# A change to a kernel

A Trainium2 kernel in raw Bass. Each change is traced through the code before it is run; then its result is given, and at the end why.

## The inputs

From the reference program:

~~~python
D_MODEL = 1024
BATCH = 1
SEQ = 256
DEPTH = 2
N_HEADS = 16
HEAD_DIM = D_MODEL // N_HEADS
D_FF = 4 * D_MODEL
N_MIXERS = 2
N_A_LAYERS = (DEPTH + 1) // 2
N_B_LAYERS = DEPTH // 2
NUM_BUCKETS = 32
MAX_DISTANCE = 128
MOBA_BLOCK = 256
MOBA_TOPK = 3
MOBA_Q_CHUNK = 64
DSA_Q_LORA = 256
DSA_KV_LORA = 256
IDX_HEADS = 8
IDX_DIM = 64
DSA_TOPK_MAX = 256
DSA_Q_CHUNK = 128
DSA_IN_DIM = DSA_Q_LORA + DSA_KV_LORA + IDX_DIM + IDX_HEADS
EPS = 1e-6
NEG = -1e30
N_CONV_LAYERS = DEPTH // 2
N_ATTN_LAYERS = DEPTH - N_CONV_LAYERS
CONV_WIDTH = 3
HEAD_DIM_2 = 64
N_HEADS_2 = D_MODEL // HEAD_DIM_2
BRANCHES = ((128, 1), (512, 4), (2048, 16))
N_BRANCHES = len(BRANCHES)
Q_WIDTH = N_BRANCHES * N_HEADS_2 * HEAD_DIM_2
D_FF_2 = -(-8 * D_MODEL // (3 * 256)) * 256
ROPE_THETA = 10000.0
RMS_EPS = 1e-6
NEG_INF = -1e30
_drawn_inputs = setup_inputs
def setup_inputs(seed=0):
    out = dict(first_inputs(seed))
    for name, value in second_inputs(seed + 1).items():
        if name != "x":
            out[name + "_2"] = value
    return out
def setup_inputs(seed=0):
    import zlib
    import numpy as np
    out = dict(_drawn_inputs(seed))
    spreads = {}
    factors = {}
    for name, (base, spread) in spreads.items():
        noise = np.random.default_rng([zlib.crc32(name.encode()), seed]).standard_normal(out[name].shape)
        drawn = base * np.exp(spread * noise) if base else spread * noise
        out[name] = __import__('jax').numpy.asarray(drawn.astype(out[name].dtype))
    for name, factor in factors.items():
        out[name] = (out[name] * factor).astype(out[name].dtype)
    return out
~~~

## The kernel

This version passes the check below. Parts that the changes do not touch are left out, as marked.

~~~python
from contextlib import ExitStack
import numpy as np
import concourse.bass as bass
from concourse import mybir
F32 = mybir.dt.float32
F32R = mybir.dt.float32r
I32 = mybir.dt.int32
ALU = mybir.AluOpType
ACT = mybir.ActivationFunctionType
AX = mybir.AxisListType
P = 128
SEQ = 256
QT = SEQ // P
D = 1024
KT = D // P
HEADS = 16
DH = 64
# ... lines 18 to 26 left out
BRANCHES = ((128, 1), (512, 4), (2048, 16))
NB = len(BRANCHES)
QW = NB * HEADS * DH
EPS = 1e-6
NEG = -1e30
# ... lines 32 to 34 left out
CAUSAL = P + SEQ
# ... lines 36 to 95 left out
        self.eng, self.sem, self.n = eng, sem, 0
# ... lines 97 to 100 left out
GAINS = ["ln_attn_0", "ln_mlp_0", "ln_attn_1", "ln_mlp_1", "final", "mix_pre_0", "mix_post_0", "ffn_pre_0",
         "ffn_post_0", "kv", "mix_pre_1", "mix_post_1", "ffn_pre_1", "ffn_post_1"]
GAIN_AT = {g: KT * n for n, g in enumerate(GAINS)}
LATENT_GAIN_AT = KT * len(GAINS)
CONV_AT = LATENT_GAIN_AT + 2 * (LORA // P)
GAIN_COLS = CONV_AT + KT * 3
C_MASK = 0
C_CAUSAL = C_MASK + NB * CAUSAL
C_IDENT = C_CAUSAL + CAUSAL
C_FREQ = C_IDENT + P
C_SIGN = C_FREQ + 1
CONST_COLS = C_SIGN + 1
def build(nc, stream, x_in, gains_in, table_in, pos_in, const_in, onehot_in, negmask_in, toeplitz, out):
    with ExitStack() as ctx:
# ... lines 115 to 122 left out
        def sem(name):
            return nc.alloc_semaphore(name)
# ... lines 125 to 128 left out
        ahi = sb("ahi", [P, KT, SEQ], F32R)
        alo = sb("alo", [P, KT, SEQ], F32R)
        region = place[0]
        place[0] += NB * KT * SEQ * 4 * 3
# ... lines 133 to 138 left out
        bias = at("bias", [P, HEADS, CAUSAL], F32, region + 3 * one)
        free1 = region + 3 * one + HEADS * CAUSAL * 4
# ... lines 141 to 148 left out
        q3 = at("q3", [P, NB * KT, SEQ], F32, region)
        k3 = at("k3", [P, NB * KT, SEQ], F32, region + NB * one)
        v3 = at("v3", [P, QT, QW], F32, region + 2 * NB * one)
# ... lines 152 to 154 left out
        clo = at("clo", [P, KT, SEQ], F32R, region + 4 * one)
        shared = place[0]
        place[0] += 3 * 2 * NB * SEQ * 4 + 2 * SEQ * 4
        y = at("y", [P, KT, SEQ], F32, shared)
        a2hi = at("a2hi", [P, KT, SEQ], F32R, shared)
        a2lo = at("a2lo", [P, KT, SEQ], F32R, shared + one)
        q_pair = at("q_pair", [P, 2, NB, SEQ], F32, shared)
        k_pair = at("k_pair", [P, 2, NB, SEQ], F32, shared + 2 * NB * SEQ * 4)
        v_pair = at("v_pair", [P, 2, NB * QT, P], F32, shared + 4 * NB * SEQ * 4)
        o_pair = at("o_pair", [P, 2, QT * P], F32, shared + 6 * NB * SEQ * 4)
        logits3 = sb("logits3", [P, 2, NB * CAUSAL])
        logits = at("logits", [P, 4, CAUSAL], F32, place[0] - 2 * NB * CAUSAL * 4)
        pt = sb("pt", [P, NB, CAUSAL])
        z = at("z", [P, 2, SEQ], F32, place[0] - NB * CAUSAL * 4)
        zz = at("zz", [P, 2, SEQ], F32, place[0] - NB * CAUSAL * 4 + 2048)
        ssum = at("ssum", [P, 2, SEQ], F32, place[0] - 2 * NB * CAUSAL * 4)
        std = at("std", [P, 2, SEQ], F32, place[0] - 2 * NB * CAUSAL * 4 + 2048)
        sq = at("sq", [P, 4, SEQ], F32, place[0] - 3 * NB * CAUSAL * 4)
        masks3 = sb("masks3", [P, NB, CAUSAL])
        causal = sb("causal", [P, CAUSAL])
        consts = sb("consts", [P, CONST_COLS - C_IDENT])
        gains = sb("gains", [P, GAIN_COLS])
        rstd = sb("rstd", [P, 2, SEQ])
        rcol = sb("rcol", [P, QT])
        cos_r = sb("cos_r", [P, SEQ])
        sin_r = sb("sin_r", [P, SEQ])
        cos_t = sb("cos_t", [P, SEQ])
        sin_t = sb("sin_t", [P, SEQ])
        ones = sb("ones", [P, P])
        eps = sb("eps", [P, 1])
        w_idx = sb("w_idx", [P, QT, IDX_HEADS])
        neg_max = sb("neg_max", [P, 4, QT])
        row_sum = sb("row_sum", [P, 4, QT])
        inv_sum = sb("inv_sum", [P, 4, QT])
        best = sb("best", [P, QT, 8])
        assert place[0] <= nc.sbuf_usable_end, place[0] - nc.sbuf_usable_end
        onehot = at("onehot", [BUCKETS, CAUSAL], F32, shared)
        table = at("table", [BUCKETS, HEADS], F32, shared + 2048)
        negmask = at("negmask", [HEADS, CAUSAL], F32, shared + 4096)
        by_dist = at("by_dist", [HEADS, CAUSAL], F32, shared + 6144)
        pos_i = at("pos_i", [P, SEQ], I32, shared + 8192)
        angle = at("angle", [P, SEQ], F32, shared + 9216)
        turns = at("turns", [P, SEQ], F32, shared + 10240)
        shifted = at("shifted", [P, SEQ], F32, shared + 11264)
        ident = consts[:, 0:P]
        bank = nc.alloc_psum_tensor("bank", [P, 8, 512], F32)
        S_BANKS, PT_BANKS, O_BANKS = (0, 1, 2, 3), (4, 5), (6, 7)
        STAT = 7
        raw_landed = [sem(f"raw_landed{n}") for n in range(RAW_SLOTS)]
        hi_split = sem("hi_split")
        lo_split = sem("lo_split")
# ... lines 206 to 212 stand in the diff
        dist_stored = sem("dist_stored")
        bias_landed = sem("bias_landed")
        ones_set = sem("ones_set")
        dist_ready = sem("dist_ready")
        dist_done = sem("dist_done")
        act_hi = sem("act_hi")
        op_ready = sem("op_ready")
        squares = sem("squares")
        sums = sem("sums")
        totals = sem("totals")
        roots = sem("roots")
        rstd_ready = sem("rstd_ready")
        col_ready = sem("col_ready")
        rcol_ready = sem("rcol_ready")
        dve_step = sem("dve_step")
        act_step = sem("act_step")
        h_ready = sem("h_ready")
        e_ready = sem("e_ready")
        scaled = sem("scaled")
        y_ready = sem("y_ready")
        yhi_ready = sem("yhi_ready")
        gate_ready = sem("gate_ready")
        tap_ready = sem("tap_ready")
        conv_ready = sem("conv_ready")
        rot_ready = sem("rot_ready")
        rope_cos = sem("rope_cos")
        rope_sin = sem("rope_sin")
        angles = sem("angles")
        sines = sem("sines")
        x_ready = sem("x_ready")
        qk_staged = sem("qk_staged")
        v_staged = sem("v_staged")
        topped = sem("topped")
        topmask_ready = sem("topmask_ready")
        s_ready = sem("s_ready")
        l_ready = sem("l_ready")
        m_ready = sem("m_ready")
        p_ready = sem("p_ready")
        i_ready = sem("i_ready")
        t_ready = sem("t_ready")
        tc_ready = sem("tc_ready")
        o_ready = sem("o_ready")
        on_ready = sem("on_ready")
        ot_ready = sem("ot_ready")
        ohi_ready = sem("ohi_ready")
        idx_ready = sem("idx_ready")
        idx_relu = sem("idx_relu")
        idx_used = sem("idx_used")
        stored = sem("stored")
        def chunk_slot(stage, u):
            return (stage.base + u) % SPLIT_SLOTS
        def lin_bank(stage, local):
            return (stage.bank_base + local) % LIN_BANKS
        def local_bank(stage, i, u):
            return (i * 2 + u // 4) if stage.quartered else i * stage.unroll + u
        def static_bank(stage, u):
            return lin_bank(stage, u // 4 if stage.quartered else u)
        AHEAD = {False: 3, True: 2}
        def in_steps(eng, step, steps, first=8):
            for u in range(first):
                step(0, u)
            with eng.Fori(0, 2) as i:
                for u in range(first, first + 4):
                    step(i, u)
            for u in range(first + 8, steps):
                step(0, u)
# ... lines 279 to 285 stand in the diff
                    g = stage.base + u
                    s = g % RAW_SLOTS
                    c = i * stage.unroll + stage.base + u
                    if g >= RAW_SLOTS:
                        sp.wait_ge(lo_split, i * stage.unroll + (g - RAW_SLOTS + 1))
                    sp.dma_start(raw[:, s, 0:width], stream[c, :, 0:width]).then_inc(raw_landed[s], 16)
                if stage.base == 0:
                    for u in range(4):
                        load(0, u)
                    for u in range(4, stage.chunks):
                        load(0, u)
                else:
                    in_loop(sp, stage, load)
            for j in range(KT // 2):
                sp.wait_ge(x_ready, 4 * (KT // 2) + j + 1)
                sp.dma_start(out[:, 2 * j:2 * j + 2, :], x[:, 2 * j:2 * j + 2, :]).then_inc(stored, 16)
            sp.wait_ge(stored, 16 * (KT // 2))
        @block.tensor
        def _(pe):
            n_stat = [0]
            n_sums = [0]
            def fmm(out_ap, stat, mov, first, last):
                return nc.tensor.matmul(out_ap, stat, mov, start=first, stop=last, skip_group_check=True)
            def features(b, slot, col, a_hi, a_lo, k0, nk, first, last, waits=None, together=1):
                for k in range(nk):
                    if waits is not None and k % together == 0:
                        pe.wait_ge(op_ready, waits + k // together + 1)
                    for n in range(2):
                        c = col(k, n)
                        o = bank[:, b, n * SEQ:(n + 1) * SEQ]
                        w_h, w_l = whi[:, slot, c:c + P], wlo[:, slot, c:c + P]
                        fmm(o, w_h, a_hi[:, k0 + k, :], first and k == 0 and n == 0, False)
                        fmm(o, w_h, a_lo[:, k0 + k, :], False, False)
                        ins = fmm(o, w_l, a_hi[:, k0 + k, :], False, last and k == nk - 1)
                return ins
            def tokens(b, slot, col, width, k0, nk, out_width=SEQ):
                for k in range(nk):
                    c = col(k)
                    for t in range(QT):
                        o = bank[:, b, t * out_width:t * out_width + width]
                        rows = slice(t * P, (t + 1) * P)
                        w_h, w_l = whi[:, slot, c:c + width], wlo[:, slot, c:c + width]
                        fmm(o, ahi[:, k0 + k, rows], w_h, k == 0 and t == 0, False)
                        fmm(o, alo[:, k0 + k, rows], w_h, False, False)
                        ins = fmm(o, ahi[:, k0 + k, rows], w_l, False, k == nk - 1)
                return ins
            def weights_ready(stage, i, u):
                pe.wait_ge(lo_split, i * stage.unroll + (stage.base + u + 1))
            def bank_free(stage, i, local):
                j = stage.bank_base + local
                if j >= LIN_BANKS:
                    per = 2 if stage.quartered else stage.unroll
                    pe.wait_ge(bank_read, i * per + (j - LIN_BANKS + 1))
            def product(stage, operand_base, operand=(ahi, alo), together=1, between=None):
# ... lines 340 to 361 left out
            def statistics():
# ... lines 363 to 365 left out
                for t in range(2):
                    ins = nc.tensor.matmul(bank[:, STAT, 0:SEQ], ones[:, :], ssum[:, t, :], start=(t == 0), stop=(t == 1))
                ins.then_inc(totals, 1)
            def latent_statistics():
# ... lines 370 to 372 left out
                nc.tensor.matmul(bank[:, STAT, :], ones[:, :], ssum[:, :, :].rearrange("p a t -> p (a t)"),
                                 start=True, stop=True).then_inc(totals, 1)
            def columns(source):
                pe.wait_ge(rstd_ready, n_stat[0])
                for t in range(QT):
                    ins = nc.tensor.matmul(bank[:, STAT, t:t + 1], rstd[0:1, source, t * P:(t + 1) * P], ones[0:1, 0:1],
                                           start=(t == 0), stop=(t == 1), skip_group_check=True)
                ins.then_inc(col_ready, 1)
            def attention(run, branches):
                base, wide = HEADS * run, branches > 1
# ... lines 383 to 385 left out
                def step(i, u):
                    h = u - ahead
                    if 0 <= h < HEADS:
# ... lines 389 to 392 left out
                        for g in range(branches):
                            b = pt_banks[g] if wide else pt_banks[h % 2]
                            src = logits3[:, h % 2, g * CAUSAL:(g + 1) * CAUSAL] if wide else logits[:, h % 4, :]
                            for c in range(3):
                                cols = slice(c * P, (c + 1) * P)
                                ins = nc.tensor.transpose(bank[:, b, cols], src[:, cols], ident)
                        ins.then_inc(t_ready, 1)
                    if u < HEADS:
                        slot, odd = (u // 2) % 2, u % 2
                        rows = slice(odd * DH, odd * DH + DH)
# ... lines 403 to 407 left out
                        for g in range(branches):
                            b = s_banks[g] if wide else s_banks[u % 4]
                            nc.tensor.matmul(bank[:, b, 0:P], q_pair[rows, slot, g, 0:P], k_pair[rows, slot, g, 0:P],
                                             start=True, stop=True, skip_group_check=True)
                            ins = nc.tensor.matmul(bank[:, b, P:CAUSAL], q_pair[rows, slot, g, P:SEQ],
                                                   k_pair[rows, slot, g, :], start=True, stop=True, skip_group_check=True)
                        ins.then_inc(s_ready, 1)
                    if 0 <= h < HEADS:
# ... lines 416 to 422 left out
                        for q in range(QT):
                            o = bank[:, b, q * P + odd * DH:q * P + odd * DH + DH]
# ... lines 425 to 432 left out
                    if h >= 2 and h % 2 == 0:
                        t = h // 2 - 1
                        pe.wait_ge(on_ready, i * 2 + (pairs + t + 1))
                        for q in range(QT):
                            ins = nc.tensor.transpose(bank[:, O_BANKS[t % 2], SEQ + q * P:SEQ + (q + 1) * P],
                                                      o_pair[:, t % 2, q * P:(q + 1) * P], ident)
                        ins.then_inc(ot_ready, 1)
                in_steps(pe, step, HEADS + ahead + 2)
            def bias_by_distance():
                pe.wait_ge(table_landed, 48)
                nc.tensor.matmul(bank[0:HEADS, 2, 0:CAUSAL], table[:, :], onehot[:, :], start=True, stop=True)\
                  .then_inc(dist_ready, 1)
            def low_rank():
                stage = BY_NAME["dsa_low"]
                j = 0
                for c in range(4):
                    weights_ready(stage, 0, c)
                    for pair in range(2 if c == 0 else 4):
# ... lines 451 to 456 left out
                        else:
                            ins = features(b, slot, lambda k, n: k * 1024 + pair * 256 + n * P, ahi, alo,
# ... lines 459 to 465 left out
            def index_scores():
                stage = BY_NAME["dsa_low"]
                pe.wait_ge(bank_read, stage.bank_base + 2)
                for h in range(IDX_HEADS):
                    rows = slice((h % 2) * DH, (h % 2) * DH + DH)
# ... lines 471 to 473 left out
                    nc.tensor.matmul(bank[:, b, 0:P], q_idx[rows, h // 2, 0:P], k_idx[rows, 0:P],
                                     start=True, stop=True, skip_group_check=True)
                    nc.tensor.matmul(bank[:, b, P:CAUSAL], q_idx[rows, h // 2, P:SEQ], k_idx[rows, :],
                                     start=True, stop=True, skip_group_check=True).then_inc(idx_ready, 1)
            def dsa_in():
                stage = BY_NAME["dsa_in"]
                for c in range(2):
                    weights_ready(stage, 0, c)
                    bank_free(stage, 0, c)
                    features(lin_bank(stage, c), chunk_slot(stage, c), lambda k, n: (2 * k + n) * P, ahi, alo, 0, KT,
# ... lines 484 to 489 left out
                for k in range(KT):
                    c = 2 * k * P
                    fmm(bank[:, b, 0:SEQ], whi[:, slot, c:c + P], ahi[:, k, :], k == 0, False)
                    fmm(bank[:, b, 0:SEQ], whi[:, slot, c:c + P], alo[:, k, :], False, False)
                    ins = fmm(bank[:, b, 0:SEQ], wlo[:, slot, c:c + P], ahi[:, k, :], False, k == KT - 1)
# ... lines 495 to 522 left out
            for n in range(2):
                if n == 1:
# ... lines 525 to 528 left out
                    attention(2, NB)
# ... lines 530 to 535 left out
        def _(act):
# ... lines 537 to 546 left out
            def first_split(g):
                act.wait_ge(raw_landed[g], 16)
                nc.scalar.activation(whi[:, g, :], raw[:, g, :], ACT.Copy).then_inc(hi_split, 1)
# ... lines 550 to 557 left out
            def root(over, width=SEQ):
                n_norm[0] += 1
                act.wait_ge(totals, n_norm[0])
                nc.scalar.activation(std[:, :, :].rearrange("p a t -> p (a t)")[:, 0:width], bank[:, STAT, 0:width],
                                     ACT.Sqrt, bias=eps[:, 0:1], scale=1.0 / over).then_inc(roots, 1)
            def high_operand(dst, gain, j):
                for k in (2 * j, 2 * j + 1):
                    nc.scalar.activation(dst[:, k, :], x[:, k, :], ACT.Copy,
                                         scale=gains[:, gain + k:gain + k + 1]).then_inc(act_hi, 1)
            def norm_operand(gain):
                for j in range(KT // 2):
                    n_x[0] += 1
                    act.wait_ge(x_ready, n_x[0])
                    high_operand(ahi, GAIN_AT[gain], j)
# ... lines 572 to 591 left out
            def into_operand(dst, gain):
                def pair(j):
                    high_operand(dst, GAIN_AT[gain], j)
                    square(x, j)
                return pair
            def scaled_for_norm(src, gain):
                def pair(j):
# ... lines 599 to 601 left out
                    for k in (2 * j, 2 * j + 1):
                        g = GAIN_AT[gain] + k
                        ins = nc.scalar.activation(y[:, k, :], src[:, k, :], ACT.Copy, scale=gains[:, g:g + 1])
# ... lines 605 to 615 left out
            def swiglu_stage(stage):
                before = banks_before(stage, "relu", "swiglu")
                def step(i, u):
                    act.wait_ge(bank_read, i * stage.unroll + (stage.bank_base + u + 1))
                    nc.scalar.activation(zz[:, 0, :], z[:, 0, :], ACT.Silu).then_inc(h_ready, 1)
                through(stage, step)
            def rope_stage(stage):
                before = banks_before(stage, "rope")
                def step(i, u):
                    b = static_bank(stage, u)
                    act.wait_ge(rope_cos, i * stage.unroll + (before + u + 1))
                    act.wait_ge(bank_read, i * stage.unroll + (stage.bank_base + u))
                    for d in range(4):
                        s = d ^ 1
                        ins = nc.scalar.activation(zz[d * 32:(d + 1) * 32, :, :].rearrange("p a t -> p (a t)"),
                                                   bank[s * 32:(s + 1) * 32, b, :], ACT.Copy)
                    ins.then_inc(rot_ready, 1)
                through(stage, step)
            def attention(run, branches):
                base, wide = HEADS * run, branches > 1
                ahead = AHEAD[wide]
                def step(i, u):
                    h = u - ahead
                    if h >= 3 and h % 2 == 1:
                        t = (h - 3) // 2
                        act.wait_ge(ot_ready, i * 2 + (base // 2 + t + 1))
                        nc.scalar.activation(ahi[:, bass.ds(i * 2 + t, 1), :],
                                             bank[:, O_BANKS[t % 2]:O_BANKS[t % 2] + 1, SEQ:2 * SEQ], ACT.Copy)\
                          .then_inc(ohi_ready, 1)
                    if 0 <= h < HEADS:
                        act.wait_ge(t_ready, i * 4 + (base + h + 1))
                        held = base + h if wide else base + h - 1
                        if held > 0:
                            act.wait_ge(o_ready, i * 4 + held)
                        if wide:
                            ins = nc.scalar.activation(pt[:, :, :], bank[:, 3:6, 0:CAUSAL], ACT.Copy)
                        else:
                            ins = nc.scalar.activation(pt[:, h % 2, :], bank[:, PT_BANKS[h % 2], 0:CAUSAL], ACT.Copy)
                        ins.then_inc(tc_ready, 1)
                    if u < HEADS:
                        s = u % 4
                        act.wait_ge(m_ready, i * 4 + (base + u + 1))
                        if wide:
                            l = logits3[:, u % 2, :].rearrange("p (g c) -> p g c", g=NB)
                            first, second = l[:, :, 0:P], l[:, :, P:CAUSAL]
                        else:
                            first, second = logits[:, s, 0:P], logits[:, s, P:CAUSAL]
                        nc.scalar.activation(first, first, ACT.Exp, bias=neg_max[:, s, 0:1],
                                             accum_out=row_sum[:, s, 0:1])
                        nc.scalar.activation(second, second, ACT.Exp, bias=neg_max[:, s, 1:2],
                                             accum_out=row_sum[:, s, 1:2]).then_inc(p_ready, 1)
                in_steps(act, step, HEADS + ahead + 2)
# ... lines 668 to 680 stand in the diff
                square(x, j)
# ... lines 682 to 687 stand in the diff
            through(BY_NAME["moba_qk"])
            through(BY_NAME["moba_v"])
            attention(0, 1)
            through_into_norm(BY_NAME["moba_o"], into_operand(a2hi, "ln_mlp_0"))
            relu_stage(BY_NAME["up_0"])
            through_into_norm(BY_NAME["down_0"], into_operand(ahi, "ln_attn_1"))
            through(BY_NAME["dsa_in"])
            act.wait_ge(bank_read, BY_NAME["dsa_low"].bank_base)
            nc.scalar.activation(sq[:, 0:2, :], z_q[:, :, :], ACT.Square)
            nc.scalar.activation(sq[:, 2:4, :], z_kv[:, :, :], ACT.Square).then_inc(squares, 1)
            n_sq[0] += 1
            n_sums[0] += 1
            for k in range(2):
                for src, at_tile in ((z_q, 0), (z_kv, 2)):
                    g = LATENT_GAIN_AT + at_tile + k
                    nc.scalar.activation(ahi[:, at_tile + k, :], src[:, k, :], ACT.Copy,
                                         scale=gains[:, g:g + 1]).then_inc(act_hi, 1)
            root(LORA, 2 * SEQ)
            for u in range(4):
                split(BY_NAME["dsa_low"], 0, u)
                if u == 0:
                    for h in range(IDX_HEADS):
                        act.wait_ge(idx_ready, h + 1)
                        if h >= 2:
                            act.wait_ge(idx_used, h - 1)
                        nc.scalar.activation(relu_s[:, h % 2, :], bank[:, 2 + h % 4, 0:CAUSAL], ACT.Relu)\
                          .then_inc(idx_relu, 1)
            attention(1, 1)
            through_into_norm(BY_NAME["dsa_o"], into_operand(a2hi, "ln_mlp_1"))
            relu_stage(BY_NAME["up_1"])
            through_into_norm(BY_NAME["down_1"], scaled_for_norm(x, "final"))
            norm_operand("mix_pre_0")
            through(BY_NAME["conv_ch"])
            def gate_high(i, u):
                act.wait_ge(conv_ready, u + 1)
                nc.scalar.activation(chi[:, 2 * u:2 * u + 2, :], conv[:, 2 * u:2 * u + 2, :], ACT.Copy).then_inc(act_hi, 1)
            through(BY_NAME["conv_b"], gate_high)
            through_into_norm(BY_NAME["conv_out"], scaled_for_norm(y, "mix_post_0"))
            norm_operand("ffn_pre_0")
            swiglu_stage(BY_NAME["gate_up_0"])
            through_into_norm(BY_NAME["ffn_down_0"], scaled_for_norm(y, "ffn_post_0"))
            norm_operand("kv")
            rope_stage(BY_NAME["dil_k"])
            for j in range(KT // 2):
                high_operand(a2hi, GAIN_AT["mix_pre_1"], j)
            through(BY_NAME["dil_v"])
            rope_stage(BY_NAME["dil_q"])
            attention(2, NB)
            through_into_norm(BY_NAME["dil_o"], scaled_for_norm(y, "mix_post_1"))
            norm_operand("ffn_pre_1")
            swiglu_stage(BY_NAME["gate_up_1"])
            through_into_norm(BY_NAME["ffn_down_1"], scaled_for_norm(y, "ffn_post_1"))
        @block.gpsimd
        def _(pool):
            G = nc.gpsimd
            def store_bias():
                whole = by_dist[:, :]
# ... lines 745 to 749 left out
            def attention(run, branches, masked=False):
                base, wide = HEADS * run, branches > 1
                if wide:
                    q_of, k_of = (a[:, :, :].rearrange("p (g k) t -> p g k t", g=NB) for a in (q3, k3))
# ... lines 754 to 760 left out
                def step(i, u):
                    if masked and u < HEADS:
                        if u >= 4:
                            pool.wait_ge(l_ready, i * 4 + (base + u - 3))
                        G.tensor_tensor(masked_bias[:, u % 4, :], bias[:, bass.ds(i * 4 + u, 1), :].squeeze(1),
                                        topmask[:, :], ALU.add).then_inc(topped, 1)
                    if u % 2 and u < HEADS - 1:
# ... lines 768 to 774 left out
                in_steps(pool, step, HEADS, first=4)
            pool.dma_start(table[:, :], table_in).then_inc(table_landed, 16)
            pool.dma_start(onehot[:, :], onehot_in).then_inc(table_landed, 16)
            pool.dma_start(negmask[:, :], negmask_in).then_inc(table_landed, 16)
            pool.wait_ge(dist_done, 1)
# ... lines 780 to 790 left out
            attention(2, NB)
        @block.vector
        def _(dve):
# ... lines 794 to 806 left out
            def first_split(g):
                dve.wait_ge(hi_split, g + 1)
                V.tensor_tensor(wlo[:, g, :], raw[:, g, :], plain(whi[:, g, :]), ALU.subtract).then_inc(lo_split, 1)
            def add_squares(j):
                if j == 0:
                    return
                if j == 1:
                    n_sq[0] += 1
                n_sq[0] += 1
                dve.wait_ge(squares, n_sq[0])
                if j == 1:
                    a = sq[:, 0:2, :]
                else:
                    dve.wait_ge(sums, n_sums[0])
                    a = ssum[:, :, :]
                V.tensor_tensor(ssum[:, :, :], a, sq[:, 2 * (j % 2):2 * (j % 2) + 2, :], ALU.add).then_inc(sums, 1)
                n_sums[0] += 1
            def inverse_root(width=SEQ):
                n_norm[0] += 1
                dve.wait_ge(roots, n_norm[0])
                V.reciprocal(rstd[:, :, :].rearrange("p a t -> p (a t)")[:, 0:width],
                             std[:, :, :].rearrange("p a t -> p (a t)")[:, 0:width]).then_inc(rstd_ready, 1)
                dve.wait_ge(rstd_ready, n_norm[0])
            def low_operand(hi, lo, gain, j):
                for k in (2 * j, 2 * j + 1):
                    n_hi[0] += 1
                    dve.wait_ge(act_hi, n_hi[0])
                    V.scalar_tensor_tensor(lo[:, k, :], x[:, k, :], gains[:, gain + k:gain + k + 1],
                                           plain(hi[:, k, :]), ALU.mult, ALU.subtract).then_inc(op_ready, 1)
            def token_scale(n):
                dve.wait_ge(col_ready, n)
                V.tensor_copy(rcol[:, :], bank[:, STAT, 0:QT]).then_inc(rcol_ready, 1)
# ... lines 839 to 841 left out
            def through(stage, step, tail=None):
                def body(i, u):
                    done = not stage.quartered or u % 4 == 3
                    if done:
# ... lines 846 to 848 left out
                        b = bank[:, lin_bank(stage, local), :].rearrange("p (a t) -> p a t", a=2)
# ... lines 850 to 854 left out
            def through_into_norm(stage, pair, tail):
                for u in range(stage.chunks):
# ... lines 857 to 859 left out
                    if done:
                        dve.wait_ge(chunk_used, stage.base + u + 1)
                        pair(0, u, j, bank[:, lin_bank(stage, j), :].rearrange("p (a t) -> p a t", a=2))
# ... lines 863 to 868 left out
                inverse_root()
            def into_operand(hi, lo, gain):
                def tail(j):
                    low_operand(hi, lo, GAIN_AT[gain], j)
                    add_squares(j)
# ... lines 874 to 884 left out
            def residual(i, u, j, b):
                d = x[:, bass.ds(j * 2, 2), :]
                V.tensor_tensor(d, b, d, ALU.add).then_inc(bank_read, 1)
# ... lines 888 to 916 left out
            def rope_stage(stage, dst):
# ... lines 918 to 921 left out
                def tail(i, u, j, b):
# ... lines 923 to 927 left out
                    V.tensor_tensor(dst[:, bass.ds(j * 2, 2), :], z[:, :, :], zz[:, :, :], ALU.add).then_inc(bank_read, 1)
                return step, tail
            def attention(run, branches, masked=False):
                base, wide = HEADS * run, branches > 1
                ahead = AHEAD[wide]
                pairs = base // 2
                if wide:
                    v_of = v3[:, :, :].rearrange("p q (g n) -> p g q n", g=NB)
# ... lines 936 to 942 left out
                def step(i, u):
                    s = u % 4
                    if u < HEADS:
                        dve.wait_ge(s_ready, i * 4 + (base + u + 1))
                        if wide:
                            l = logits3[:, u % 2, :].rearrange("p (g c) -> p g c", g=NB)
                            V.scalar_tensor_tensor(l, bank[:, 0:3, 0:CAUSAL], SCALE, masks3[:, :, :],
                                                   ALU.mult, ALU.add).then_inc(l_ready, 1)
                            first, second, axes = l[:, :, 0:P], l[:, :, P:CAUSAL], AX.XY
                        else:
# ... lines 953 to 958 left out
                            V.scalar_tensor_tensor(l, bank[:, S_BANKS[s], 0:CAUSAL], SCALE, b,
                                                   ALU.mult, ALU.add).then_inc(l_ready, 1)
# ... lines 961 to 963 left out
                        V.tensor_reduce(neg_max[:, s, 1:2], second, axes, ALU.max, negate=True).then_inc(m_ready, 1)
                    if 1 <= u <= HEADS:
                        dve.wait_ge(p_ready, i * 4 + (base + u))
                        V.reciprocal(inv_sum[:, (u - 1) % 4, :], row_sum[:, (u - 1) % 4, :]).then_inc(i_ready, 1)
                    h = u - ahead
                    if h >= 3 and h % 2 == 1:
                        t = (h - 3) // 2
                        dve.wait_ge(ohi_ready, i * 2 + (pairs + t + 1))
                        V.tensor_tensor(alo[:, bass.ds(i * 2 + t, 1), :],
                                        bank[:, O_BANKS[t % 2]:O_BANKS[t % 2] + 1, SEQ:2 * SEQ],
                                        plain(ahi[:, bass.ds(i * 2 + t, 1), :]), ALU.subtract).then_inc(op_ready, 1)
                    if 1 <= h < HEADS and h % 2 == 1:
                        t = h // 2
                        dve.wait_ge(o_ready, i * 4 + (base + h + 1))
                        dve.wait_ge(i_ready, i * 4 + (base + h + 1))
                        if t >= 2:
                            dve.wait_ge(ot_ready, i * 2 + (pairs + t - 1))
                        inv = inv_sum[:, (h - 1) % 4:(h - 1) % 4 + 2, :].rearrange("p h q -> p q h")
                        V.tensor_tensor(o_pair[:, t % 2, :].rearrange("p (q h d) -> p q h d", q=QT, h=2),
                                        bank[:, O_BANKS[t % 2], 0:SEQ].rearrange("p (q h d) -> p q h d", q=QT, h=2),
                                        inv.unsqueeze(3).to_broadcast([P, QT, 2, DH]), ALU.mult).then_inc(on_ready, 1)
                        if h < HEADS - 4:
                            stage_v(i, t + 2)
                in_steps(dve, step, HEADS + ahead + 2, first=ahead + 5)
            def normed(j, add):
                n_x[0] += 1
                dve.wait_ge(scaled, n_x[0])
                tiles = slice(2 * j, 2 * j + 2)
                if add:
                    own.link(V.tensor_tensor(y[:, tiles, :], y[:, tiles, :], both(rstd[:, 0, :]), ALU.mult))
                    V.tensor_tensor(x[:, tiles, :], x[:, tiles, :], y[:, tiles, :], ALU.add).then_inc(x_ready, 1)
                else:
                    V.tensor_tensor(x[:, tiles, :], y[:, tiles, :], both(rstd[:, 0, :]), ALU.mult).then_inc(x_ready, 1)
            def normed_operand(gain, add=True):
                for j in range(KT // 2 + 1):
                    if j < KT // 2:
                        normed(j, add)
                    if j:
                        low_operand(ahi, alo, GAIN_AT[gain], j - 1)
                        add_squares(j - 1)
                inverse_root()
            def top_keys():
                own.link(V.tensor_tensor(score[:, :], score[:, :], causal[:, :], ALU.add))
                halves = ((0, slice(0, P)), (1, slice(P, CAUSAL)))
                for _ in range(TOPK // 8):
                    for t, cols in halves:
                        ins = V.max(best[:, t, :], score[:, cols])
                    own.link(ins)
                    for t, cols in halves:
                        ins = V.match_replace(score[:, cols], best[:, t, :], score[:, cols], TAKEN)
                    own.link(ins)
# ... lines 1015 to 1021 stand in the diff
            magic = 12582912.0
            own.link(V.tensor_scalar(turns[:, :], angle[:, :], 1.0 / (2 * np.pi), magic, ALU.mult, ALU.add))
            own.link(V.tensor_scalar(turns[:, :], turns[:, :], -magic, None, ALU.add))
            two_pi = 2 * np.pi
            part1 = 6.28125
            part2 = float(np.round((two_pi - part1) * 2 ** 21) / 2 ** 21)
            part3 = float(two_pi - part1 - part2)
            for part in (part1, part2, part3):
                own.link(V.scalar_tensor_tensor(angle[:, :], turns[:, :], -part, angle[:, :], ALU.mult, ALU.add))
            edge = 3.1415925
            own.link(V.tensor_scalar(shifted[:, :], angle[:, :], float(np.pi / 2), None, ALU.add))
            own.link(V.tensor_scalar(turns[:, :], shifted[:, :], float(np.pi), -two_pi, ALU.is_gt, ALU.mult))
# ... lines 1034 to 1049 stand in the diff
                                     ALU.mult))
            token_scale(1)
            through(BY_NAME["moba_v"], tokens_into(v1, D))
            dve.wait_ge(bias_landed, 16)
            attention(0, 1)
            through_into_norm(BY_NAME["moba_o"], residual, into_operand(a2hi, a2lo, "ln_mlp_0"))
            for n in range(2):
                if n == 1:
                    stage = BY_NAME["dsa_in"]
                    for c in range(3):
                        if c < 2:
                            dve.wait_ge(chunk_used, stage.base + c + 1)
                            V.tensor_tensor((z_q, z_kv)[c][:, :, :],
                                            bank[:, lin_bank(stage, c), :].rearrange("p (a t) -> p a t", a=2),
                                            both(rstd[:, 0, :]), ALU.mult).then_inc(bank_read, 1)
                        else:
                            dve.wait_ge(low_bank, 1)
                            V.tensor_tensor(k_idx[:, :], bank[:, lin_bank(stage, 2), 0:SEQ], rstd[:, 0, :], ALU.mult)\
                             .then_inc(bank_read, 1)
                            token_scale(2)
                            dve.wait_ge(chunk_used, stage.base + 3)
                            for t in range(QT):
                                ins = V.tensor_scalar(w_idx[:, t, :],
                                                      bank[:, lin_bank(stage, 3), t * IDX_HEADS:(t + 1) * IDX_HEADS],
                                                      rcol[:, t:t + 1], IDX_SCALE, ALU.mult, ALU.mult)
                            ins.then_inc(bank_read, 1)
                        split(stage, 0, c)
                    n_sq[0] += 1
                    dve.wait_ge(squares, n_sq[0])
                    n_sums[0] += 1
                    V.tensor_tensor(ssum[:, :, :], sq[:, 0:4:2, :], sq[:, 1:4:2, :], ALU.add).then_inc(sums, 1)
                    for k in range(2):
                        for src, tile in ((z_q, 0), (z_kv, 2)):
                            g = LATENT_GAIN_AT + tile + k
                            n_hi[0] += 1
                            dve.wait_ge(act_hi, n_hi[0])
                            V.scalar_tensor_tensor(alo[:, tile + k, :], src[:, k, :], gains[:, g:g + 1],
                                                   plain(ahi[:, tile + k, :]), ALU.mult, ALU.subtract)\
                             .then_inc(op_ready, 1)
                    inverse_root(2 * SEQ)
                    stage = BY_NAME["dsa_low"]
                    j = 0
                    lows = 1
                    for c in range(4):
                        pairs = 2 if c == 0 else 4
                        for pair in range(pairs):
                            if pair == pairs - 1:
                                dve.wait_ge(chunk_used, stage.base + c + 1)
                            else:
                                lows += 1
                                dve.wait_ge(low_bank, lows)
                            b = bank[:, lin_bank(stage, j), :].rearrange("p (a t) -> p a t", a=2)
# ... lines 1102 to 1111 left out
                        if c == 0:
                            token_scale(3)
                            for h in range(IDX_HEADS):
# ... lines 1115 to 1117 left out
                                for t, cols in ((0, slice(0, P)), (1, slice(P, CAUSAL))):
# ... lines 1119 to 1121 left out
                                    else:
                                        ins = V.scalar_tensor_tensor(score[:, cols], relu_s[:, h % 2, cols], w,
                                                                     score[:, cols], ALU.mult, ALU.add)
                                ins.then_inc(idx_used, 1)
                    dve.wait_ge(idx_used, IDX_HEADS)
                    dve.wait_ge(mask_landed, 32)
# ... lines 1128 to 1132 left out
                through_into_norm(BY_NAME[f"down_{n}"], residual,
                                  into_operand(ahi, alo, "ln_attn_1") if n == 0 else add_squares)
            normed_operand("mix_pre_0", add=False)
# ... lines 1136 to 1142 left out
            def conv_tail(i, u, j, b):
                dve.wait_ge(gate_ready, i * ch.unroll + (u + 1))
                d = conv[:, bass.ds(j, 1), :]
                for tap in range(3):
                    w = gains[:, bass.ds(j * 3 + (CONV_AT + tap), 1)]
# ... lines 1148 to 1150 left out
                    else:
                        dve.wait_ge(tap_ready, i * (ch.unroll * 3) + (u * 3 + tap))
                        ins = V.scalar_tensor_tensor(d, src, w, d, ALU.mult, ALU.add)
# ... lines 1154 to 1171 left out
            through_into_norm(BY_NAME["conv_out"], before_norm, add_squares)
            normed_operand("ffn_pre_0")
            for n in range(2):
                if n == 1:
# ... lines 1176 to 1179 left out
                    for j in range(KT // 2):
                        low_operand(a2hi, a2lo, GAIN_AT["mix_pre_1"], j)
                    through(BY_NAME["dil_v"], tokens_into(v3, QW))
                    through(BY_NAME["dil_q"], *rope_stage(BY_NAME["dil_q"], q3))
                    attention(2, NB)
                    through_into_norm(BY_NAME["dil_o"], before_norm, add_squares)
# ... lines 1186 to 1188 left out
                through_into_norm(down, before_norm, add_squares)
# ... lines 1190 to 1199 left out
def shape_constants():
# ... lines 1201 to 1207 left out
    consts[:, C_CAUSAL:C_IDENT] = np.where(dist >= 0, 0.0, NEG)
    consts[:, C_IDENT:C_IDENT + P] = np.eye(P)
    half = DH // 2
    freq = (10000.0 ** (-np.arange(half, dtype=np.float32).astype(np.float64) / half)).astype(np.float32)
    consts[:, C_FREQ] = np.tile(freq, P // half)
    consts[:, C_SIGN] = np.where(np.arange(P) % DH < half, -1.0, 1.0)
# ... lines 1214 to 1219 left out
    negmask = np.broadcast_to(np.where(at_dist >= 0, 0.0, NEG).astype(np.float32), (HEADS, CAUSAL))
    return consts, onehot, np.ascontiguousarray(negmask)
def packed(inp):
    stream = np.zeros((CHUNKS, P, CW), np.float32)
    at = [0]
    def put(tiles):
        k, _, n = tiles.shape
        stream[at[0], :, :k * n] = tiles.transpose(1, 0, 2).reshape(P, k * n)
# ... lines 1228 to 1234 left out
    def quartered(w, tiles):
        for c in range(0, D, 2 * P):
            for k0, nk in QUARTERS[tiles]:
# ... lines 1238 to 1243 left out
    for n in range(2):
        if n == 1:
# ... lines 1246 to 1252 left out
            low(inp["dsa_w_uk"][0].transpose(2, 0, 1).reshape(LORA, HEADS * DH))
            low(inp["dsa_w_uv"][0].transpose(1, 0, 2).reshape(LORA, HEADS * DH))
# ... lines 1255 to 1269 left out
def packed_gains(inp):
    rows = {"ln_attn_0": inp["ln_attn"][0], "ln_attn_1": inp["ln_attn"][1], "ln_mlp_0": inp["ln_mlp"][0],
# ... lines 1272 to 1281 left out
def kernel(**inputs):
# ... lines 1283 to 1285 left out
    consts, onehot, negmask = shape_constants()
    arrays = {
# ... lines 1288 to 1294 left out
        "ahead_mask": negmask,
# ... lines 1296 to 1299 left out
    toeplitz = nc.dram_tensor("bias_by_head", (HEADS, P, CAUSAL), F32).ap()
# ... lines 1301 to 1305 left out
~~~

## The check

Each version is built for the chip and then run in the instruction-level simulator with its race detector on. The run must end, and the outputs must be finite and agree with the reference within bounds. A version can fail by a data race, a semaphore race, a deadlock, NaN or inf, wrong values, a read of memory that it has not written, or a refusal by the build. The simulator fills memory that was never written with NaN and refuses most reads of bytes that still belong to an earlier tile.

## Change 1, to the kernel above

~~~diff
--- before.py
+++ after.py
@@ -206,7 +206,8 @@
         chunk_used = sem("chunk_used")
         low_bank = sem("low_bank")
         bank_read = sem("bank_read")
-        x_landed = sem("x_landed")
+        gains_landed = sem("gains_landed")
+        x_landed = [sem(f"x_landed{half}") for half in range(2)]
         const_landed = sem("const_landed")
         mask_landed = sem("mask_landed")
         table_landed = sem("table_landed")
@@ -279,7 +280,10 @@
         block = ctx.enter_context(nc.Block())
         @block.sync
         def _(sp):
-            sp.dma_start(x[:, :, :], x_in).then_inc(x_landed, 16)
+            sp.dma_start(gains[:, :], gains_in).then_inc(gains_landed, 16)
+            for half in range(2):
+                tiles = slice(half * KT // 2, (half + 1) * KT // 2)
+                sp.dma_start(x[:, tiles, :], x_in[:, tiles, :]).then_inc(x_landed[half], 16)
             for stage in STAGES:
                 width = 6 * 2 * P if stage.contraction == HID2_TILES else CW
                 def load(i, u, stage=stage, width=width):
@@ -668,13 +672,10 @@
             act.dma_start(pos_i[:, :], bass.AP(tensor=pos_in.tensor, offset=0, ap=[[0, P], [1, SEQ]]))\
                .then_inc(const_landed, 16)
             act.dma_start(consts[:, :], const_in[:, C_IDENT:CONST_COLS]).then_inc(const_landed, 16)
-            act.dma_start(gains[:, :], gains_in).then_inc(const_landed, 16)
-            act.dma_start(masks3[:, :, :], const_in[:, 0:C_CAUSAL].rearrange("p (g c) -> p g c", g=NB))\
-               .then_inc(mask_landed, 16)
-            act.dma_start(causal[:, :], const_in[:, C_CAUSAL:C_IDENT]).then_inc(mask_landed, 16)
-            act.wait_ge(x_landed, 16)
-            act.wait_ge(const_landed, 48)
+            act.wait_ge(gains_landed, 16)
             for j in range(KT // 2):
+                if j % 2 == 0:
+                    act.wait_ge(x_landed[j // 2], 16)
                 high_operand(ahi, GAIN_AT["ln_attn_0"], j)
             first_split(0)
             for j in range(KT // 2):
@@ -682,6 +683,9 @@
             first_split(1)
             act.wait_ge(ones_set, 2)
             root(D)
+            act.dma_start(masks3[:, :, :], const_in[:, 0:C_CAUSAL].rearrange("p (g c) -> p g c", g=NB))\
+               .then_inc(mask_landed, 16)
+            act.dma_start(causal[:, :], const_in[:, C_CAUSAL:C_IDENT]).then_inc(mask_landed, 16)
             for n, dst in enumerate((sin_t, cos_t)):
                 act.wait_ge(angles, n + 1)
                 nc.scalar.activation(dst[:, :], angle[:, :] if n == 0 else shifted[:, :], ACT.Sin).then_inc(sines, 1)
@@ -1015,7 +1019,19 @@
                 V.tensor_scalar(topmask[:, :], score[:, :], TAKEN / 2, NEG, ALU.is_gt, ALU.mult).then_inc(topmask_ready, 1)
             V.memset(ones[:, :], 1.0).then_inc(ones_set, 1)
             V.memset(eps[:, :], EPS).then_inc(ones_set, 1)
-            dve.wait_ge(const_landed, 48)
+            dve.wait_ge(gains_landed, 16)
+            for j in range(KT // 2):
+                if j % 2 == 0:
+                    dve.wait_ge(x_landed[j // 2], 16)
+                low_operand(ahi, alo, GAIN_AT["ln_attn_0"], j)
+            first_split(0)
+            for j in range(KT // 2):
+                add_squares(j)
+            first_split(1)
+            inverse_root()
+            dve.wait_ge(dist_ready, 1)
+            V.tensor_tensor(by_dist[:, :], bank[0:HEADS, 2, 0:CAUSAL], negmask[:, :], ALU.add).then_inc(dist_done, 1)
+            dve.wait_ge(const_landed, 32)
             own.link(V.tensor_copy(angle[:, :], pos_i[:, :]))
             own.link(V.tensor_scalar(angle[:, :], angle[:, :], consts[:, C_FREQ - C_IDENT:C_FREQ - C_IDENT + 1], None,
                                      ALU.mult))
@@ -1034,16 +1050,6 @@
             own.link(V.tensor_tensor(shifted[:, :], shifted[:, :], turns[:, :], ALU.add))
             V.tensor_scalar(angle[:, :], angle[:, :], -edge, edge, ALU.max, ALU.min).then_inc(angles, 1)
             V.tensor_scalar(shifted[:, :], shifted[:, :], -edge, edge, ALU.max, ALU.min).then_inc(angles, 1)
-            dve.wait_ge(x_landed, 16)
-            for j in range(KT // 2):
-                low_operand(ahi, alo, GAIN_AT["ln_attn_0"], j)
-            first_split(0)
-            for j in range(KT // 2):
-                add_squares(j)
-            first_split(1)
-            inverse_root()
-            dve.wait_ge(dist_ready, 1)
-            V.tensor_tensor(by_dist[:, :], bank[0:HEADS, 2, 0:CAUSAL], negmask[:, :], ALU.add).then_inc(dist_done, 1)
             through(BY_NAME["moba_qk"], scaled_into(qk1))
             dve.wait_ge(sines, 2)
             own.link(V.tensor_scalar(sin_t[:, :], sin_t[:, :], consts[:, C_SIGN - C_IDENT:C_SIGN - C_IDENT + 1], None,
~~~

### Trace

1. The diff, hunk by hunk.
- Semaphores: `x_landed` becomes a list of two, and `gains_landed` is new.
- SP: `gains` is now loaded from SP, then `x` in two halves.
- ACT head: the `gains`, `masks3` and `causal` loads leave. The waits `x_landed` 16 and `const_landed` 48 become `gains_landed` 16 and one `x_landed[j // 2]` per half.
- ACT after `root(D)`: the `masks3` and `causal` loads return, on `mask_landed`.
- DVE head: `const_landed` 48 goes. The norm block (operands, splits 0 and 1, squares, `inverse_root`, `by_dist`) moves ahead of the angle block, which now waits `const_landed` 32.
- DVE later: the old copy of the norm block and its `x_landed` wait go.

2. The halves of x. `half * KT // 2` with KT = 8 gives 0 and 4, and `(half + 1) * KT // 2` gives 4 and 8, so the slices are 0:4 and 4:8. Together they cover all eight tiles once. The source `x_in[:, tiles, :]` has the shape of its destination if `x_in` is [P, KT, SEQ]. Each row of a half is 4 x 256 x 4 = 4096 contiguous bytes over 128 partitions. Each half has its own semaphore, so 16 means that half has landed; partial counts from the other half cannot mix in.

3. Does any reader of x run before its half? ACT `high_operand(..., j)` reads tiles 2j and 2j+1. At j = 0 it waits `x_landed[0]`; j = 1 reads tiles 2 and 3, still half 0; at j = 2 it waits `x_landed[1]`; j = 3 reads tiles 6 and 7. The `square(x, j)` loop follows both waits. DVE `low_operand` has the same indexing and its own waits `dve.wait_ge(x_landed[j // 2], 16)`. The first DVE write of x is `residual`, far behind both. Each read is covered on its own engine.

4. Gains. The writer is SP's first DMA. ACT waits `gains_landed` 16 before its first scale, and DVE waits the same before its first `low_operand`. Later conv and latent uses sit behind these on the same engines. No printed PE or Pool line reads `gains`.

5. Constants. The remaining increments of `const_landed` are `pos_i` and `consts`, 16 each, so 32 is the full total and no increment of a third DMA can stand in for one of these. DVE's first read of them, `tensor_copy(angle, pos_i)`, follows the wait. ACT lost its `const_landed` wait: does ACT read either? Its printed uses are `gains`, `eps` and `angle`/`shifted`; the last two follow `act.wait_ge(angles, n + 1)`. `eps` is behind `ones_set` 2.

6. PE reads `ident`, a slice of `consts`, in attention transposes. Is that still ordered after the load? An attention transpose takes probabilities that ACT wrote under `p_ready`; ACT's Exp waits `m_ready`, which DVE raises in `attention(0, 1)`, after `const_landed` 32 in its program. PE's exact wait is in lines 389 to 392, left out. The data path through that chain places the load first.

7. Masks. `masks3` and `causal` have their own `sb` allocations, with no overlay placed from them: `z`, `zz`, `ssum`, `std`, `sq` are computed from `place[0]` just after `pt`, before `masks3` is allocated. The later issue therefore overwrites nothing. DVE waits `mask_landed` 32 after the index scores, before the top-key work on `causal`, and long before `masks3` in `attention(2, NB)`. Total increments are 2 x 16 = 32, so the wait can be met. ACT issues them after `root`, without a wait of its own.

8. Is there now a cycle between ACT and DVE? ACT: operands, `first_split(0)`, squares, `first_split(1)`, `root`, mask DMAs, then waits `angles` 1 and 2. DVE: eight `low_operand` steps on `act_hi` 1 to 8, split 0 on `hi_split` 1, `add_squares`, split 1 on `hi_split` 2, `inverse_root` on `roots`, then `dist_ready`, then angles. Everything DVE takes from ACT before raising `angles` is issued by ACT before its `angles` wait. `first_split(0)` needs only `raw_landed[0]`. If ACT's squares wait on reuse of `sq`, DVE is in `add_squares` by then, in the same relative order as in ACT.

9. The new dependency is `angles` behind `dist_ready`. Could PE raise `dist_ready` only after work that ACT does behind its Sin? PE's main order is in lines 495 to 522, left out. `bias_by_distance` itself waits only `table_landed` 48, three Pool DMAs. At the `dist_ready` wait DVE has given just two `lo_split` increments, in either version; a PE instruction before the distance matmul that needed a third chunk would have blocked the earlier version as well. So PE cannot need ACT's splits from chunk 2 on. `sums`, needed for statistics, is raised in the moved block itself. No cycle forms from the printed lines.

10. The overlay at `shared`. In bytes: `negmask` 4096–5632, `by_dist` 6144–7680, `pos_i` 8192–9216, `angle` 9216–10240, `turns` to 11264, `shifted` to 12288. The angle work does not touch `by_dist`, so Pool's bias store, released by `dist_done`, may run beside it. `k_pair` covers 6144–12288 and is staged by Pool: can it hit `angle` or `shifted` while they are in use? Staging needs projected queries and keys, which DVE produces in `through(BY_NAME["moba_qk"], ...)`, after its angle instructions. ACT's Sin precedes ACT's splits in `through(BY_NAME["moba_qk"])`, so chunks from 2 on come after Sin. Pool's own wait (754 to 760, 780 to 790) is left out; staging needs the key projection, whose chunks go well past the two early ones.

11. Same-engine hazards in the angle block. Its dependent steps stay under `own.link`, unchanged. Neighbour before: `by_dist`, other bytes. Neighbour after: the `moba_qk` scaling, which reads a PSUM bank and `rstd`. `rstd` is closed by `dve.wait_ge(rstd_ready, n_norm[0])` inside `inverse_root`. `dve.wait_ge(sines, 2)` still guards `sin_t`.

12. PSUM. DVE reads bank 2 in `by_dist` after `dist_ready`. The next PE use of bank 2, in `attention(0, 1)`, comes after chunk 2, which needs a `lo_split` of 3, and DVE raises that only after `by_dist` in its program. The Trainium skill's PSUM page warns that two engines in one bank and quadrant collide; this order keeps them apart, VectorE being strict FIFO. Bank 7 order through `totals`, `roots` and `rstd_ready` is unaltered.

13. Counters and ones. `n_hi`, `n_sq`, `n_sums`, `n_norm` advance in the same sequence, since the block moved whole. The memset of `ones` still precedes it. PE's waits in `statistics` (363 to 365) are left out; `sums` come after the memset in DVE's FIFO. Semaphores grow by two.

14. Weighing. The riskiest new order is `angles` behind `dist_ready` while ACT holds later splits; it is closed by step 9, because only two chunks are split before that wait in either version. The riskiest access is `consts` without ACT's old wait, closed by `dve.wait_ge(const_landed, 32)`. A left-out wait on the old `x_landed` or on 48 would break it, but none is printed. The forecast is a pass.

Verdict before the run: it passes the check (chance of passing: 90 in 100).

### Result

The version passed the check.

## Why change 1 passed

A near version failed with a semaphore race:

~~~text
SemaphoreRace: Activation (I-8350) waits for semaphore $109 x_landed >= 32, which can be met by SP (I-118) (incremented it to 16), SP (I-119) (incremented it to 32) and also by SP (I-119) (incremented it to 32), SP (I-120) (incremented it to 48): on hardware the wait may pass after either.
~~~

From that version to this one:

~~~diff
--- before.py
+++ after.py
@@ -207,5 +207,6 @@
         low_bank = sem("low_bank")
         bank_read = sem("bank_read")
-        x_landed = sem("x_landed")
+        gains_landed = sem("gains_landed")
+        x_landed = [sem(f"x_landed{half}") for half in range(2)]
         const_landed = sem("const_landed")
         mask_landed = sem("mask_landed")
@@ -280,8 +281,8 @@
         @block.sync
         def _(sp):
-            sp.dma_start(gains[:, :], gains_in).then_inc(x_landed, 16)
+            sp.dma_start(gains[:, :], gains_in).then_inc(gains_landed, 16)
             for half in range(2):
                 tiles = slice(half * KT // 2, (half + 1) * KT // 2)
-                sp.dma_start(x[:, tiles, :], x_in[:, tiles, :]).then_inc(x_landed, 16)
+                sp.dma_start(x[:, tiles, :], x_in[:, tiles, :]).then_inc(x_landed[half], 16)
             for stage in STAGES:
                 width = 6 * 2 * P if stage.contraction == HID2_TILES else CW
@@ -672,7 +673,8 @@
                .then_inc(const_landed, 16)
             act.dma_start(consts[:, :], const_in[:, C_IDENT:CONST_COLS]).then_inc(const_landed, 16)
+            act.wait_ge(gains_landed, 16)
             for j in range(KT // 2):
                 if j % 2 == 0:
-                    act.wait_ge(x_landed, 32 + 8 * j)
+                    act.wait_ge(x_landed[j // 2], 16)
                 high_operand(ahi, GAIN_AT["ln_attn_0"], j)
             first_split(0)
@@ -1018,4 +1020,16 @@
             V.memset(ones[:, :], 1.0).then_inc(ones_set, 1)
             V.memset(eps[:, :], EPS).then_inc(ones_set, 1)
+            dve.wait_ge(gains_landed, 16)
+            for j in range(KT // 2):
+                if j % 2 == 0:
+                    dve.wait_ge(x_landed[j // 2], 16)
+                low_operand(ahi, alo, GAIN_AT["ln_attn_0"], j)
+            first_split(0)
+            for j in range(KT // 2):
+                add_squares(j)
+            first_split(1)
+            inverse_root()
+            dve.wait_ge(dist_ready, 1)
+            V.tensor_tensor(by_dist[:, :], bank[0:HEADS, 2, 0:CAUSAL], negmask[:, :], ALU.add).then_inc(dist_done, 1)
             dve.wait_ge(const_landed, 32)
             own.link(V.tensor_copy(angle[:, :], pos_i[:, :]))
@@ -1037,15 +1051,4 @@
             V.tensor_scalar(angle[:, :], angle[:, :], -edge, edge, ALU.max, ALU.min).then_inc(angles, 1)
             V.tensor_scalar(shifted[:, :], shifted[:, :], -edge, edge, ALU.max, ALU.min).then_inc(angles, 1)
-            for j in range(KT // 2):
-                if j % 2 == 0:
-                    dve.wait_ge(x_landed, 32 + 8 * j)
-                low_operand(ahi, alo, GAIN_AT["ln_attn_0"], j)
-            first_split(0)
-            for j in range(KT // 2):
-                add_squares(j)
-            first_split(1)
-            inverse_root()
-            dve.wait_ge(dist_ready, 1)
-            V.tensor_tensor(by_dist[:, :], bank[0:HEADS, 2, 0:CAUSAL], negmask[:, :], ALU.add).then_inc(dist_done, 1)
             through(BY_NAME["moba_qk"], scaled_into(qk1))
             dve.wait_ge(sines, 2)
~~~

The change loads `gains` and the two halves of `x` by three SP DMAs and starts computing before all three have landed. That is where it could most easily break. It holds because each DMA has its own semaphore: `.then_inc(gains_landed, 16)` and `.then_inc(x_landed[half], 16)`. Each wait for 16 is therefore the whole total of its semaphore, and only the named DMA can meet it.

The near version put all three on one `x_landed`, so its total was 48. Its `act.wait_ge(x_landed, 32 + 8 * j)` gives 32 at j = 0 and 48 at j = 2. The message says that 32 can be met after I-118 and I-119, or after I-119 and I-120. By their order in the code these are likely `gains`, half 0 and half 1. In the second case `high_operand` could scale by gains that have not landed. DVE's wait had the same form.

The rule comes from the message, and the Trainium skill's DMA page agrees: completion is not FIFO per issuing engine, and two DMAs in flight should not share one semaphore. `const_landed` is still shared by two DMAs safely, because its wait for 32 is the full total. The passing run is the simulator's; a chip run is not run.

The trace in hindsight. The forecast was right. Step 2 decided it, with "Each half has its own semaphore"; step 4 did the same for `gains`, and step 5 recounted `const_landed` to its full 32. Step 14 ranked other places as riskiest, though the near version shows the landing waits were the ones that broke.

Steps 6, 8, 9, 10, 12 and 13 leaned partly on left-out lines: PE's main order and attention waits, the body of `square`, bank numbering, Pool's staging waits and PE's statistics wait. The result settles, for this simulator, that none of them hides a deadlock, a race or an old wait on `x_landed`.

To carry over. When a load is split into several DMAs so that work can start early, check that every wait for part of the data has a semaphore of its own, or waits for the full total, or leaves uncounted only increments that are ordered after the wait or after the increments it counts, because DMAs from one queue need not complete in issue order.
